# A change to a kernel

A Trainium2 kernel in Tile for eight cores. Each change is traced through the code before it is run; then its result is given, and at the end why.

## The inputs

From the reference program:

~~~python
D_MODEL = 2048
BATCH = 1
SEQ = 512
DEPTH = 1
CTX_LEN = 256
GRID_W = 64
D_MIX = D_MODEL
W_CONV = D_MIX // 2
W_LRU = D_MIX - W_CONV
N_CONV_GROUPS = 16
N_LRU_HEADS = 16
LRU_HEAD_DIM = W_LRU // N_LRU_HEADS
CONV_A_WIDTH = 3
CONV_A_LEFT = 1
CONV_B_WIDTH = 4
CONV_B_LEFT = 2
LRU_C = 8.0
N_DIR = 2
D_IN_PROJ = 4 * W_CONV + 2 * W_LRU
EPS = 1e-6
kernel_name = "hybrid_conv_rglru_parallel_heads_dit"
_drawn_inputs = setup_float32
def setup_float32(seed: int = 0) -> dict:
    key = jax.random.key(0)
    ks = jax.random.split(key, 20)
    f = jnp.float32
    nrm = lambda k, s, sc: jax.random.normal(k, s, f) * sc
    a0 = jax.random.uniform(ks[17], (DEPTH, N_DIR, W_LRU), f, 0.9, 0.999)
    s = a0 ** (1.0 / LRU_C)
    lru_lambda = jnp.log(s) - jnp.log1p(-s)
    return {
        "x": nrm(ks[0], (BATCH, SEQ, D_MODEL), 1.0),
        "c": nrm(ks[1], (BATCH, D_MODEL), 1.0),
        "ctx": nrm(ks[2], (BATCH, CTX_LEN, D_MODEL), 1.0),
        "c_ctx": nrm(ks[3], (D_MODEL,), 1.0),
        "norm_g": 1.0 + nrm(ks[4], (DEPTH, D_MODEL), 0.02),
        "w_ada": nrm(ks[5], (DEPTH, D_MODEL, 3 * D_MODEL), 0.5 * D_MODEL ** -0.5),
        "b_ada": nrm(ks[6], (DEPTH, 3 * D_MODEL), 0.02),
        "w_in": nrm(ks[7], (DEPTH, D_MODEL, D_IN_PROJ), D_MODEL ** -0.5),
        "w_conv_a": nrm(ks[8], (DEPTH, CONV_A_WIDTH, W_CONV), CONV_A_WIDTH ** -0.5),
        "w_conv_b": nrm(ks[9], (DEPTH, CONV_B_WIDTH, W_LRU), CONV_B_WIDTH ** -0.5),
        "b_conv_b": nrm(ks[10], (DEPTH, W_LRU), 0.02),
        "lru_wa": nrm(ks[11], (DEPTH, N_DIR, N_LRU_HEADS, LRU_HEAD_DIM, LRU_HEAD_DIM), LRU_HEAD_DIM ** -0.5),
        "lru_ba": nrm(ks[12], (DEPTH, N_DIR, W_LRU), 0.02),
        "lru_wx": nrm(ks[13], (DEPTH, N_DIR, N_LRU_HEADS, LRU_HEAD_DIM, LRU_HEAD_DIM), LRU_HEAD_DIM ** -0.5),
        "lru_bx": nrm(ks[14], (DEPTH, N_DIR, W_LRU), 0.02),
        "lru_lambda": lru_lambda,
        "w_out": nrm(ks[15], (DEPTH, D_MIX, D_MODEL), D_MIX ** -0.5),
        "final_g": 1.0 + nrm(ks[16], (D_MODEL,), 0.02),
    }
def setup_float32(seed=0):
    import zlib
    import numpy as np
    out = dict(_drawn_inputs(seed))
    spreads = {}
    factors = {'norm_g': 5.216,
     'lru_ba': 200.0,
     'lru_bx': 200.0,
     'final_g': 22.976,
     'ctx': 48.584,
     'c_ctx': 64.0,
     'b_conv_b': 64.0,
     'lru_lambda': 24.328,
     'w_conv_b': 7.345,
     'lru_wa': 8.0,
     'lru_wx': 8.0}
    for name, (base, spread) in spreads.items():
        noise = np.random.default_rng([zlib.crc32(name.encode()), seed]).standard_normal(out[name].shape)
        drawn = base * np.exp(spread * noise) if base else spread * noise
        out[name] = __import__('jax').numpy.asarray(drawn.astype(out[name].dtype))
    for name, factor in factors.items():
        out[name] = (out[name] * factor).astype(out[name].dtype)
    return out
def setup_inputs():
    return {k: jnp.asarray(v).astype(jnp.bfloat16) for k, v in setup_float32(0).items()}
~~~

## The kernel

This version passes the check below.

~~~python
import concourse.bass as bass
from concourse import mybir
from concourse.libnrt import CoreAddress, get_dma_mask_from_physical, logical_to_physical_core_id
from concourse.masks import make_identity
from concourse.replica_groups import get_cc_xor_peer_info
BF = mybir.dt.bfloat16
F32 = mybir.dt.float32
ACT = mybir.ActivationFunctionType
ALU = mybir.AluOpType
ALL = ("core_a", "core_b", "hbm")
COLS = ("hbm", "core_a", "core_b")
GROUPS = [list(range(8))]
EPS = 1e-6
POOL = [mybir.EngineType.Pool]
def input_shard_spec():
    return {
        "x": (None, None, "hbm"),
        "ctx": (None, None, "hbm"),
        "norm_g": (None, COLS),
        "w_in": (None, "hbm", None),
        "w_conv_a": (None, None, ALL),
        "w_conv_b": (None, None, ALL),
        "b_conv_b": (None, ALL),
        "lru_wa": (None, None, ALL, None, None),
        "lru_wx": (None, None, ALL, None, None),
        "lru_ba": (None, None, ALL),
        "lru_bx": (None, None, ALL),
        "lru_lambda": (None, None, ALL),
        "w_out": (None, None, COLS),
        "final_g": (COLS,),
    }
def physical(arm, rank):
    return logical_to_physical_core_id(arm.logical - arm.logical % 8 + rank, arm.node_id_4)
def kernel(tc, ins, outs):
    nc = tc.nc
    out = outs[0]
    with (
        tc.sbuf_pool(name="sb", bufs=1) as sb,
        tc.psum_pool(name="ps", bufs=1) as ps,
        tc.manual_schedule(),
    ):
        V, A, G, T = nc.vector, nc.scalar, nc.gpsimd, nc.tensor
        dma = nc.sync.dma_start
        def after(inst, other):
            tc.add_manual_dep(
                inst.ins, other.ins.name, mybir.DependencyInfo(mybir.DependencyClass.Sync, mybir.DependencyReason.DATA), reason="pace the loads"
            )
            return inst
        xt = [sb.tile([128, 1024], BF, name=f"xt{i}") for i in range(6)]
        crow = sb.tile([128, 2, 16], BF, name="crow")
        def xload(i):
            src = ins["x"][0, 128 * i : 128 * i + 128, :] if i < 4 else ins["ctx"][0, 128 * i - 512 : 128 * i - 384, :]
            return dma(out=xt[i][:], in_=src)
        wssf = sb.tile([128, 16, 2, 129], F32, name="wss")
        wss = wssf[:].bitcast(BF)
        rfinf = wssf[:].rearrange("p k s c -> p (k s) c")
        rfin = rfinf.bitcast(BF)
        rss = sb.tile([128, 6], F32, name="rss")
        allS = sb.tile([128, 8, 4], F32, name="allS")
        allH = sb.tile([128, 8, 4], F32, name="allH")
        rv_ = {s: sb.tile([128, 512], BF, name=f"rv{s}") for s in range(6)}
        rvc = sb.tile([128, 256], BF, name="rvc")
        rbias = sb.tile([128, 2], F32, name="rbias")
        yall = [sb.tile([128, 8, 512], BF, name="yall0"), sb.tile([128, 8, 512], BF, name="yall1")]
        G.memset(wssf[:, :, 0, 128:129], 0.0)
        prow = sb.tile([50, 128], BF, name="prow")
        lam = sb.tile([2, 128], BF, name="lam")
        xload(0)
        dma(out=xt[1][:, 0:512], in_=ins["x"][0, 128:256, 0:512])
        dma(out=crow[:, 0, :], in_=ins["c"][0, :].rearrange("(p k) -> p k", k=16))
        ident = sb.tile([128, 128], BF, name="ident")
        make_identity(nc, ident[:])
        G.dma_start(out=crow[:, 1, :], in_=ins["c_ctx"][:].rearrange("(p k) -> p k", k=16))
        G.dma_start(out=prow[0:2, :], in_=ins["norm_g"][0, :].rearrange("(j p) -> j p", p=128))
        dma(out=lam[:], in_=ins["lru_lambda"][0])
        dma(out=prow[2:50, :], in_=ins["b_ada"][0, :].rearrange("(j p) -> j p", p=128))
        prow2 = sb.tile([12, 128], BF, name="prow2")
        adav = ins["w_ada"][0, :, :].rearrange("(p k) c -> p k c", k=16)
        wgt = sb.tile([128, 16, 256], BF, name="wsc", tag="wgt")
        pidA = A.partition_id()
        colA = (pidA % 2) * 1024 + (pidA // 2) * 256
        for k0, k1 in ((0, 8), (8, 16)):
            A.dma_start(out=wgt[:, k0:k1, :], in_=adav[:, k0:k1, bass.ds(colA + 2048, 256)])
        pid = nc.sync.partition_id()
        jS = pid // 2
        colS = (pid % 2) * 1024 + jS * 256
        dma(out=xt[1][:, 512:1024], in_=ins["x"][0, 128:256, 512:1024])
        for i in range(2, 4):
            xload(i)
        win = [sb.tile([128, 8, 256], BF, name=f"win{s}", tag=f"win{s}") for s in range(6)]
        wv = ins["w_in"][0, :, :].rearrange("(k p) c -> p k c", p=128)
        def winload(s, k0=0, k1=8):
            return dma(out=win[s][:, k0:k1, :], in_=wv[:, k0:k1, bass.ds(jS * 256 + 1024 * s, 256)])
        winload(4, 0, 4)
        dma(out=prow2[0:2, :], in_=ins["lru_ba"][0])
        dma(out=prow2[2:4, :], in_=ins["lru_bx"][0])
        dma(out=prow2[4:7, :], in_=ins["w_conv_a"][0])
        dma(out=prow2[7:11, :], in_=ins["w_conv_b"][0])
        dma(out=prow2[11:12, :], in_=ins["b_conv_b"][:, :])
        pidV = V.partition_id()
        halfV = pidV % 2
        colV = halfV * 8 + (pidV // 2) * 2
        colX = (pidV // 2) * 256
        with tc.collective(
            replica_groups=GROUPS,
            shared_outs=[t[:] for t in (rss, allS, allH, rvc, rbias, *yall, *rv_.values(), wssf)],
            sems=20,
        ) as cc:
            def pair_send(dst, src, sem):
                for arm in tc.SwitchCoreId(POOL, n=128):
                    peer = get_cc_xor_peer_info(arm.logical, 1, node_id_4=arm.node_id_4)
                    cc.remote_dma(dst, src, remote_sem=cc.sems[sem], pid=peer.peer_pid, routing_id=peer.peer_routing_id, dma_engine_mask=peer.peer_dma_mask)
                cc.wait_inc(cc.sems[sem], 16, acquire=[dst])
            def allgather(dst, src, sem):
                inc = cc.remote_dma_broadcast_einops(dst, src, remote_sem=cc.sems[sem], repeat="R p f -> S p R f")
                cc.wait_inc(cc.sems[sem], inc, acquire=[dst])
            ones = sb.tile([128, 128], BF, name="ones")
            G.memset(ones[:], 1.0)
            eps = sb.tile([128, 1], F32, name="eps")
            G.memset(eps[:], EPS)
            mhalf = sb.tile([128, 6], F32, name="mhalf")
            G.memset(mhalf[:], -0.5)
            wbd = sb.tile([128, 2, 2, 128], BF, name="wbd")
            G.memset(wbd[:], 0.0)
            vl = sb.tile([128, 8, 67], BF, name="vl")
            vc = sb.tile([128, 259], BF, name="vc")
            G.memset(vl[:], 0.0)
            G.memset(vc[:], 0.0)
            tmask = sb.tile([12, 64], BF, name="tmask")
            G.memset(tmask[:], 1.0)
            for base, cm, st_ in ((-9, 1, 1), (72, -1, -1), (-7, 1, 0), (10, -1, 0)):
                G.affine_select(out=tmask[:], in_=tmask[:], pattern=[[st_, 64]], compare_op=ALU.is_ge, fill=0.0, base=base, channel_multiplier=cm)
            cu = sb.tile([128, 8, 66], BF, name="cu")
            G.memset(cu[:], 0.0)
            G.memset(wssf[:, :, 1, :], 0.0)
            junk = sb.tile([128, 1], F32, name="junk")
            sqa = sb.tile([128, 1024], BF, name="sqa")
            sqv = sb.tile([128, 1024], BF, name="sqv")
            ss = sb.tile([128, 6], F32, name="ss")
            rs = sb.tile([128, 6], F32, name="rs")
            def sumsq(i):
                if i not in (0, 1, 5):
                    return A.activation(sqa[:], xt[i][:], ACT.Square, accum_out=ss[:, i : i + 1])
                return V.scalar_tensor_tensor(sqv[:], xt[i][:], 1.0, xt[i][:], op0=ALU.mult, op1=ALU.mult, accum_out=ss[:, i : i + 1])
            def rstd(lo, hi):
                V.tensor_add(rs[:, lo:hi], ss[:, lo:hi], rss[:, lo:hi])
                V.tensor_scalar(rs[:, lo:hi], rs[:, lo:hi], 1.0 / 2048, EPS, op0=ALU.mult, op1=ALU.add)
                G.tensor_tensor(rs[:, lo:hi], rs[:, lo:hi], mhalf[:, lo:hi], op=ALU.pow)
            def bank(name, tag="B"):
                return ps.tile([128, 512], F32, name=name, tag=tag, bufs=4)
            warm = bank("warm")
            def spin(n):
                for _ in range(n):
                    T.matmul(warm[:].rearrange("p (a b) -> p a b", a=4), ident[:], ident[:].unsqueeze(1).broadcast_to([128, 4, 128]), start=True, stop=True)
            th = sb.tile([128, 2, 16], F32, name="th")
            sc2 = sb.tile([128, 16, 2], BF, name="sc2")
            ch = sb.tile([128, 2, 16], F32, name="ch")
            prm = sb.tile([128, 2], F32, name="prm")
            bad = sb.tile([128, 3, 2], F32, name="bad")
            b1 = sb.tile([128, 2], F32, name="b1")
            sp = sb.tile([128, 2], F32, name="sp")
            m4 = sb.tile([128, 2], F32, name="m4")
            p2 = sb.tile([128, 2], F32, name="p2")
            b1p = sb.tile([128, 2], F32, name="b1p")
            ppl = ps.tile([128, 52], BF, name="ppl", tag="B", bufs=4)
            ppr, plam = ppl[:, 0:50], ppl[:, 50:52]
            tpk = [ps.tile([128, 2, 512], BF, name=f"tpk{m}", tag="A", bufs=4) for m in range(4)]
            ms = sb.tile([128, 2, 2], F32, name="ms")
            msh = sb.tile([128, 2, 2], F32, name="msh")
            def ada(w, pa):
                for j in range(2):
                    for k in range(16):
                        last = T.matmul(pa[:, j, :], w[:, k, 128 * j : 128 * j + 128], sc2[:, k, :], start=(k == 0), stop=(k == 15))
                return last
            def xtrans(i):
                for k in range(8):
                    T.transpose(tpk[k // 2][:, k % 2, 128 * i : 128 * i + 128], xt[i][:, 128 * k : 128 * k + 128], ident[:])
            pa = [ps.tile([128, 2], F32, name=f"pa{j}", tag="B", bufs=4) for j in range(2)]
            pidT = T.partition_id()
            own = (pidT % 2) * 128
            oth = 128 - own
            colT = (pidT // 2) * 256
            spin(2)
            xtrans(0)
            spin(4)
            T.transpose(plam, lam[:], ident[0:2, 0:2])
            T.transpose(ppr, prow[:], ident[0:50, 0:50])
            A.activation(th[:], crow[:], ACT.Tanh, scale=0.5)
            A.activation(sp[:], plam, ACT.Softplus, scale=-1.0)
            A.activation(junk[:], eps[:], ACT.Tanh)
            sumsq(0)
            V.tensor_scalar(ch[:], crow[:], 0.5, None, op0=ALU.mult)
            for v in range(2):
                V.scalar_tensor_tensor(sc2[:, :, v], th[:, v, :], 1.0, ch[:, v, :], op0=ALU.add, op1=ALU.mult)
            V.tensor_copy(prm[:], ppr[:, 0:2])
            V.tensor_copy(bad[:], ppr[:, 2:50].rearrange("p (s q) -> p s q", s=3)[:, :, bass.ds(colV, 2)])
            V.tensor_scalar_add(b1[:], bad[:, 1, :], 1.0)
            V.tensor_mul(b1p[:], b1[:], prm[:])
            V.tensor_scalar_mul(m4[:], sp[:], -4.0)
            V.tensor_scalar_mul(p2[:], sp[:], 2.0)
            for k in range(16):
                if k == 8:
                    spin(5)
                for j in range(2):
                    lastpa = T.matmul(pa[j][:], wgt[:, k, 128 * j : 128 * j + 128], sc2[:, k, :], start=(k == 0), stop=(k == 15))
            A.activation(ms[:, 1, :], pa[1][:], ACT.Identity, scale=prm[:, 1:2], bias=b1p[:, 1:2])
            V.tensor_scalar(ms[:, 0, :], pa[0][:], b1[:, 0:1], prm[:, 0:1], op0=ALU.add, op1=ALU.mult)
            allgather(allS[:], ms[:].rearrange("p a b -> p (a b)"), 10)
            after(winload(4, 4, 8), lastpa)
            xload(4)
            xload(5)
            sumsq(1)
            for i in range(1, 4):
                xtrans(i)
            prq = sb.tile([128, 12], F32, name="prq")
            wt = sb.tile([128, 64], F32, name="wt")
            wtl = sb.tile([128, 2, 64], F32, name="wtl")
            hb = sb.tile([128, 4], F32, name="hb")
            wah = sb.tile([128, 3], F32, name="wah")
            dgb = sb.tile([128, 4, 128], BF, name="dgb")
            dga = sb.tile([128, 3, 128], BF, name="dga")
            wb = lambda j: prq[:, 7 + j : 8 + j]
            bcv = prq[:, 11:12]
            sumsq(2)
            sown = sb.tile([128, 4, 4], F32, name="sown")
            shown = sb.tile([128, 4, 4], F32, name="shown")
            half = lambda t: t[:].rearrange("p (j h) f -> p j h f", h=2)[:, :, bass.ds(halfV, 1), :].rearrange("p j h f -> p j (h f)")
            V.tensor_copy(sown[:], half(allS))
            sq3 = sumsq(3)
            pair_send(rss[:, 0:4], ss[:, 0:4], 0)
            scl = lambda t, k, v: t[:, k // 2, (k % 2) * 2 + v : (k % 2) * 2 + v + 1]
            hT = sb.tile([128, 8, 512], BF, name="hT")
            hT2 = sb.tile([128, 8, 512], BF, name="hT2")
            hTc = sb.tile([128, 8, 256], BF, name="hTc")
            for k in range(8):
                if k < 6:
                    V.tensor_scalar_mul(hT[:, k, :], tpk[k // 2][:, k % 2, :], scl(sown, k, 0))
                else:
                    A.activation(hT[:, k, :], tpk[k // 2][:, k % 2, :], ACT.Identity, scale=scl(sown, k, 0))
            def pmm(p, s, off, x, lo, n, last=True, ks=(0, 1, 2, 3, 4, 5, 6, 7), first=True):
                for k in ks:
                    T.matmul(p[:, 0:n], win[s][:, k, bass.ds(off, 128)], x[:, k, lo : lo + n], start=(first and k == ks[0]), stop=(k == ks[-1] and last))
            def fold(p, src, n=512):
                T.matmul(p[:, 0:n], ident[:], src, start=False, stop=True)
            def proj(s, off, x=None, last=True, **kw):
                p = bank(f"p{s}")
                pmm(p, s, off, hT2 if x is None else x, 0, 512, last, **kw)
                return p
            sn = {s: sb.tile([128, 512], BF, name=f"sn{s}") for s in range(6)}
            snc = sb.tile([128, 256], BF, name="snc")
            r8 = lambda ap: ap.rearrange("p (a b) -> p a b", a=8)
            after(dma(out=wss[:, 0:8, 0, 0:256], in_=adav[:, 0:8, bass.ds(colS, 256)]), sq3)
            dma(out=wss[:, 8:16, 0, 0:256], in_=adav[:, 8:16, bass.ds(colS, 256)])
            w5 = winload(5)
            pvp = proj(4, oth, hT, ks=(0, 1, 2, 3, 6, 4, 7, 5))
            ppr2 = ps.tile([128, 12], BF, name="ppr2", tag="B", bufs=4)
            T.transpose(ppr2[:], prow2[:], ident[0:12, 0:12])
            pwt = ps.tile([128, 64], F32, name="pwt", tag="B", bufs=4)
            T.matmul(pwt[:], prow2[:], tmask[:], start=True, stop=True)
            rstd(0, 4)
            V.tensor_copy(prq[:], ppr2[:])
            V.tensor_copy(wt[:], pwt[:])
            V.tensor_scalar_mul(hb[:], prq[:, 0:4], 0.5)
            V.tensor_scalar_mul(wah[:], prq[:, 4:7], 0.5)
            sumsq(4)
            ev4 = A.activation(sn[4][:], pvp[:], ACT.Identity)
            pair_send(rv_[4][:], sn[4][:], 2)
            dR = sb.tile([128, 6, 128], BF, name="dR")
            for i in range(4):
                V.tensor_scalar_mul(dR[:, i, :], ident[:], rs[:, i : i + 1])
            after(w5, sumsq(5))
            for j in range(2):
                G.tensor_scalar(dgb[:, j, :], ident[:], wb(j), None, op0=ALU.mult)
            pair_send(rss[:, 4:6], ss[:, 4:6], 1)
            for j in range(2, 4):
                G.tensor_scalar(dgb[:, j, :], ident[:], wb(j), None, op0=ALU.mult)
            tpc = [ps.tile([128, 4, 256], BF, name=f"tpc{m}", tag="A", bufs=4) for m in range(2)]
            for i in range(2):
                for k in range(8):
                    T.transpose(tpc[k // 4][:, k % 4, 128 * i : 128 * i + 128], xt[4 + i][:, 128 * k : 128 * k + 128], ident[:])
            pvo = bank("pvo")
            pmm(pvo, 4, own, hT, 0, 512, last=False, ks=(0, 1, 2, 3))
            pR = bank("pR", "A")
            T.matmul(pR[:], ones[:], dR[:, 0:4, :].rearrange("p a b -> p (a b)"), start=True, stop=True)
            pmm(pvo, 4, own, hT, 0, 512, last=False, ks=(4, 5, 6, 7), first=False)
            Rb = sb.tile([128, 768], BF, name="Rb")
            for k in range(4):
                V.tensor_scalar_mul(hTc[:, k, :], tpc[0][:, k, :], scl(sown, k, 1))
                A.activation(hTc[:, 4 + k, :], tpc[1][:, k, :], ACT.Identity, scale=scl(sown, 4 + k, 1))
                if k == 1:
                    A.activation(Rb[:, 0:512], pR[:], ACT.Identity)
            for k in range(4):
                V.tensor_mul(hT2[:, k, :], hT[:, k, :], Rb[:, 0:512])
                if k == 1:
                    rstd(4, 6)
            pah = ps.tile([128, 2, 2], F32, name="pah", tag="A", bufs=4)
            ada(wss[:, :, 0, :], pah)
            for j in range(2):
                lastmod = V.tensor_scalar(msh[:, j, :], pah[:, j, :], bad[:, 0, j : j + 1], None, op0=ALU.add)
            allgather(allH[:], msh[:].rearrange("p a b -> p (a b)"), 11)
            after(winload(3, 0, 4), lastmod)
            G.tensor_mul(hT2[:, 7, :], hT[:, 7, :], Rb[:, 0:512])
            fold(pvo, rv_[4][:])
            for i in (4, 5):
                V.tensor_scalar_mul(dR[:, i, :], ident[:], rs[:, i : i + 1])
            pcx = bank("pcx", "A")
            pmm(pcx, 4, oth, hTc, 0, 256)
            after(winload(3, 4, 8), A.activation(snc[:], pcx[:, 0:256], ACT.Identity))
            for h in range(2):
                for w, nm in enumerate(("lru_wa", "lru_wx")):
                    dma(out=wbd[64 * h : 64 * h + 64, :, w, 64 * h : 64 * h + 64], in_=ins[nm][0, :, h].rearrange("d i j -> i d j"))
            pair_send(rvc[:], snc[:], 5)
            pcv = bank("pcv", "A")
            pmm(pcv, 4, own, hTc, 0, 256)
            for k in (4, 5):
                V.tensor_mul(hT2[:, k, :], hT[:, k, :], Rb[:, 0:512])
            pRc = bank("pRc", "A")
            T.matmul(pRc[:, 0:256], ones[:], dR[:, 4:6, :].rearrange("p a b -> p (a b)"), start=True, stop=True)
            V.tensor_copy(shown[:], half(allH))
            shb = sb.tile([128, 8, 2], BF, name="shb")
            V.tensor_copy(shb[:].rearrange("p a v -> p (a v)"), shown[:].rearrange("p a b -> p (a b)"))
            def shift(k):
                if k in (4, 5, 6, 7):
                    A.activation(hT2[:, k, :], hT2[:, k, :], ACT.Identity, bias=scl(shown, k, 0))
                else:
                    (G if k == 3 else V).tensor_scalar(hT2[:, k, :], hT2[:, k, :], scl(shown, k, 0), None, op0=ALU.add)
            pbias = ps.tile([128, 2, 2], F32, name="pbias", tag="A", bufs=4)
            for m in range(2):
                for k in range(8):
                    T.matmul(pbias[:, m, :], win[4][:, k, 128 * m : 128 * m + 128], shb[:, k, :], start=(k == 0), stop=(k == 7))
            bsb = sb.tile([128, 2, 2], F32, name="bsb")
            V.tensor_mul(hT2[:, 6, :], hT[:, 6, :], Rb[:, 0:512])
            vcf = sb.tile([128, 256], F32, name="vcf")
            shift(0)
            shift(4)
            A.activation(Rb[:, 512:768], pRc[:, 0:256], ACT.Identity)
            shift(1)
            shift(3)
            V.tensor_copy(bsb[:, 1, :], pbias[:, bass.ds(1 - halfV, 1), :].rearrange("p a b -> p (a b)"))
            bcp = V.tensor_copy(bsb[:, 0, :], pbias[:, bass.ds(halfV, 1), :].rearrange("p a b -> p (a b)"))
            pair_send(rbias[:], bsb[:, 1, :], 4)
            shift(5)
            V.tensor_tensor(vl[:, :, 2:66], r8(pvo[:]), r8(Rb[:, 0:512]), op=ALU.mult)
            V.tensor_add(vcf[:], pcv[:, 0:256], rvc[:])
            btot = sb.tile([128, 2], F32, name="btot")
            V.tensor_add(btot[:], bsb[:, 0, :], rbias[:])
            V.tensor_mul(vc[:, 2:258], vcf[:], Rb[:, 512:768])
            V.tensor_scalar(wtl[:, 0, :], wt[:], btot[:, 0:1], bcv, op0=ALU.mult, op1=ALU.add)
            shift(6)
            shift(7)
            shift(2)
            for j in range(3):
                G.tensor_scalar(dga[:, j, :], ident[:], wah[:, j : j + 1], None, op0=ALU.mult)
            wgt = sb.tile([128, 16, 256], BF, name="wgt", tag="wgt")
            after(dma(out=wgt[:], in_=adav[:, :, bass.ds(colS + 4096, 256)]), bcp)
            pqp = bank("pqp")
            pmm(pqp, 5, oth, hT2, 0, 512, last=False, ks=(0, 4, 1, 5))
            pcl = bank("pcl", "A")
            for j in range(4):
                T.matmul(r8(pcl[:]), dgb[:, j, :], vl[:, :, j : j + 64], start=(j == 0), stop=(j == 3))
            pcc = bank("pcc", "A")
            for j in range(4):
                T.matmul(pcc[:, 0:256], dgb[:, j, :], vc[:, j : j + 256], start=(j == 0), stop=(j == 3))
            pmm(pqp, 5, oth, hT2, 0, 512, last=False, ks=(6, 2, 3), first=False)
            xb = sb.tile([128, 1024], BF, name="xb")
            V.tensor_tensor(r8(xb[:, 256:768]), r8(pcl[:]), wtl[:, 0, :].unsqueeze(1).broadcast_to([128, 8, 64]), op=ALU.add)
            V.tensor_scalar(wtl[:, 1, :], wt[:], btot[:, 1:2], bcv, op0=ALU.mult, op1=ALU.add)
            V.tensor_scalar(xb[:, 0:256], pcc[:, 0:256], wtl[:, 1, 32:33], None, op0=ALU.add)
            V.tensor_add(xb[:, 0:2], pcc[:, 0:2], wtl[:, 1, 0:2])
            V.tensor_add(xb[:, 254:256], pcc[:, 254:256], wtl[:, 1, 62:64])
            G.tensor_copy(xb[:, 768:1024], xb[:, 0:256])
            tg = [[sb.tile([128, 768], F32, name=f"tg{d}{w}") for w in range(2)] for d in range(2)]
            def gates(lat, d):
                lo_x, n = (256, 512) if lat else (0, 256)
                for w in range(2):
                    pg = bank("pg", "A")
                    T.matmul(pg[:, 0:n], wbd[:, d, w, :], xb[:, lo_x : lo_x + n], start=True, stop=True)
                    lo = (256 if d == 0 else 0) if lat else (0 if d == 0 else 512)
                    A.activation(tg[d][w][:, lo : lo + n], pg[:, 0:n], ACT.Tanh, scale=0.5, bias=hb[:, 2 * w + d : 2 * w + d + 1])
            gates(True, 0)
            pmm(pqp, 5, oth, hT2, 0, 512, ks=(7,), first=False)
            gates(False, 0)
            ev5 = V.tensor_copy(sn[5][:], pqp[:])
            pair_send(rv_[5][:], sn[5][:], 3)
            wout = sb.tile([128, 16, 256], BF, name="wout")
            wov = ins["w_out"][0, :, :].rearrange("(q p) c -> p q c", p=128)
            after(dma(out=wout[:, 8:16, :], in_=wov[:, 8:16, :]), ev5)
            dma(out=wout[:, 0:8, :], in_=wov[:, 0:8, :])
            for i in (1, 2, 0):
                winload(i)
            fgb = sb.tile([128, 256], BF, name="fgb")
            dma(out=fgb[:], in_=ins["final_g"][:].partition_broadcast(128))
            qn = sb.tile([128, 512], F32, name="qn")
            tq = sb.tile([128, 512], F32, name="tq")
            qs = sb.tile([128, 512], BF, name="qs")
            av = [sb.tile([128, 768], F32, name=f"av{d}") for d in range(2)]
            tau = [sb.tile([128, 768], F32, name=f"tau{d}") for d in range(2)]
            st = [sb.tile([128, 768], BF, name=f"st{d}") for d in range(2)]
            bv = [sb.tile([128, 768], BF, name=f"bv{d}") for d in range(2)]
            ix = [sb.tile([128, 768], BF, name=f"ix{d}") for d in range(2)]
            hv = [sb.tile([128, 768], BF, name=f"hv{d}") for d in range(2)]
            def decay(d):
                A.activation(av[d][:], tg[d][0][:], ACT.Exp, scale=m4[:, d : d + 1], bias=m4[:, d : d + 1])
                A.activation(tau[d][:], tg[d][0][:], ACT.Tanh, scale=p2[:, d : d + 1], bias=p2[:, d : d + 1])
                V.scalar_tensor_tensor(ix[d][:], tg[d][1][:], 1.0, xb[:, 256 * d : 256 * d + 768], op0=ALU.add, op1=ALU.mult)
                V.scalar_tensor_tensor(ix[d][:], av[d][:], 1.0, ix[d][:], op0=ALU.add, op1=ALU.mult)
            def drive(d):
                (G if d else V).tensor_mul(bv[d][:], ix[d][:], st[d][:])
            def scan(d):
                o = slice(None) if d == 0 else slice(None, None, -1)
                V.tensor_tensor_scan(hv[d][:, o], av[d][:, o], bv[d][:, o], 0.0, op0=ALU.mult, op1=ALU.add)
            gcol = sb.tile([128, 2], F32, name="gcol")
            dg = sb.tile([128, 2, 128], BF, name="dg")
            gtb = sb.tile([128, 256], BF, name="gtb")
            tgg = sb.tile([128, 512], F32, name="tgg")
            gs = sb.tile([128, 512], F32, name="gs")
            cs = sb.tile([128, 512], BF, name="cs")
            yb = sb.tile([128, 512], BF, name="yb")
            def gate_fold(lo, hi):
                for q in range(lo, hi):
                    G.tensor_mul(wout[:, q, :], wout[:, q, :], gtb[:])
            decay(0)
            pqo = proj(5, own)
            pgc = ps.tile([128, 2], F32, name="pgc", tag="B", bufs=4)
            for j in range(2):
                for k in range(16):
                    T.matmul(pgc[:, j : j + 1], wgt[:, k, 128 * j : 128 * j + 128], sc2[:, k, 0:1], start=(k == 0), stop=(k == 15))
            V.tensor_add(gcol[:], pgc[:], bad[:, 2, :])
            for j in range(2):
                V.tensor_scalar_mul(dg[:, j, :], ident[:], gcol[:, j : j + 1])
            gates(True, 1)
            gates(False, 1)
            pgp = bank("pgp")
            pmm(pgp, 3, oth, hT2, 0, 512, last=False, ks=(0, 1))
            pgr = ps.tile([128, 256], F32, name="pgr", tag="A", bufs=4)
            T.matmul(pgr[:], ones[:], dg[:].rearrange("p a b -> p (a b)"), start=True, stop=True)
            V.tensor_copy(gtb[:], pgr[:])
            V.tensor_add(qn[:], pqo[:], rv_[5][:])
            pmm(pgp, 3, oth, hT2, 0, 512, ks=(2, 3, 4, 5, 6, 7), first=False)
            decay(1)
            V.tensor_copy(sn[3][:], pgp[:])
            gate_fold(8, 13)
            pair_send(rv_[3][:], sn[3][:], 6)
            for d in range(2):
                A.activation(st[d][:], tau[d][:], ACT.Sqrt, scale=0.0625)
            gate_fold(13, 16)
            drive(1)
            A.activation(tq[:], qn[:], ACT.Tanh, scale=0.5)
            pcp = proj(1, oth)
            A.activation(sn[1][:], pcp[:], ACT.Identity)
            pair_send(rv_[1][:], sn[1][:], 7)
            pup = proj(2, oth)
            A.activation(sn[2][:], pup[:], ACT.Identity)
            pair_send(rv_[2][:], sn[2][:], 8)
            pbp = proj(0, oth)
            A.activation(sn[0][:], pbp[:], ACT.Identity)
            pair_send(rv_[0][:], sn[0][:], 9)
            pgo = proj(3, own)
            drive(0)
            scan(0)
            scan(1)
            gsum = sb.tile([128, 512], F32, name="gsum")
            V.scalar_tensor_tensor(qs[:], tq[:], 1.0, qn[:], op0=ALU.add, op1=ALU.mult)
            V.tensor_add(yb[:], hv[0][:, 256:768], hv[1][:, 0:512])
            V.tensor_mul(yb[:], yb[:], qs[:])
            pco_ = proj(1, own)
            hs = lambda t: slice(256 * t, 256 * t + 256)
            allgather(yall[1][:], yb[:], 12)
            V.tensor_add(gsum[:], pgo[:], rv_[3][:])
            A.activation(tgg[:], gsum[:], ACT.Tanh, scale=0.5)
            A.activation(junk[:], eps[:], ACT.Sqrt)
            V.tensor_add(cs[:], pco_[:], rv_[1][:])
            gate_fold(0, 8)
            V.scalar_tensor_tensor(gs[:], tgg[:], 1.0, gsum[:], op0=ALU.add, op1=ALU.mult)
            r4 = lambda ap: ap.rearrange("p (a b) -> p a b", a=4)
            ya = [sb.tile([128, 256], BF, name=f"ya{t}") for t in range(2)]
            bg = sb.tile([128, 512], BF, name="bg")
            su = sb.tile([128, 512], F32, name="su")
            sbb = sb.tile([128, 512], F32, name="sbb")
            for t in range(2):
                puo = bank("puo")
                pmm(puo, 2, own, hT2, 256 * t, 256)
                pbo = bank("pbo")
                pmm(pbo, 0, own, hT2, 256 * t, 256)
                ct = cu[:, 4 * t : 4 * t + 4, :]
                V.tensor_add(su[:, hs(t)], puo[:, 0:256], rv_[2][:, hs(t)])
                V.tensor_tensor(ct[:, :, 1:65], r4(su[:, hs(t)]), r4(cs[:, hs(t)]), op=ALU.mult)
                pz = bank("pz")
                for j in range(3):
                    T.matmul(r4(pz[:, 0:256]), dga[:, j, :], ct[:, :, j : j + 64], start=(j == 0), stop=(j == 2))
                V.tensor_add(sbb[:, hs(t)], pbo[:, 0:256], rv_[0][:, hs(t)])
                V.tensor_mul(bg[:, hs(t)], sbb[:, hs(t)], gs[:, hs(t)])
                V.tensor_mul(ya[t][:], pz[:, 0:256], bg[:, hs(t)])
                allgather(yall[0][:, :, hs(t)], ya[t][:], 13 + t)
            osbf = sb.tile([128, 4, 129], F32, name="osb")
            osb = osbf[:].bitcast(BF)
            sqo = sb.tile([128, 256], BF, name="sqo")
            po = [ps.tile([128, 256], F32, name=f"po{i}", tag="A", bufs=4) for i in range(4)]
            def out_b(i):
                if i == 3:
                    T.matmul(po[i][:], ident[:], xt[i][:, bass.ds(colT, 256)], start=True, stop=False)
                for r in range(8):
                    T.matmul(po[i][:], yall[1][:, r, 128 * i : 128 * i + 128], wout[:, 8 + r, :], start=(i < 3 and r == 0), stop=False)
            def out_a(i):
                for r in range(8):
                    T.matmul(po[i][:], yall[0][:, r, 128 * i : 128 * i + 128], wout[:, r, :], start=False, stop=(r == 7))
            xo = [sb.tile([128, 256], F32, name=f"xo{i}") for i in range(3)]
            tot = sb.tile([128, 4], F32, name="tot")
            fin = [sb.tile([128, 8, 256], BF, name=f"fin{i}", tag=f"win{(4, 5, 3, 1)[i]}") for i in range(4)]
            def ship(i):
                res = po[i]
                if i < 3:
                    res = xo[i]
                    V.tensor_add(res[:], po[i][:], xt[i][:, bass.ds(colX, 256)])
                A.activation(sqo[:], res[:], ACT.Square, accum_out=osbf[:, i, 128:129])
                V.tensor_mul(osb[:, i, 0:256], res[:], fgb[:])
                for arm in tc.SwitchCoreId(POOL, n=128):
                    me = arm.logical % 8
                    dst = physical(arm, 0)
                    addr = CoreAddress.from_physical(dst)
                    slot = (me % 2) * 4 + me // 2
                    cc.remote_dma(
                        rfinf[:, 8 * i + slot, :],
                        osbf[:, i, :],
                        remote_sem=cc.sems[15 + i],
                        pid=addr.pnc,
                        routing_id=addr.rid,
                        dma_engine_mask=get_dma_mask_from_physical(physical(arm, me), dst),
                    )
                    if me == 0:
                        total = sum(bin(get_dma_mask_from_physical(physical(arm, r), dst)).count("1") for r in range(8))
                        cc.wait_inc(cc.sems[15 + i], total, acquire=[rfinf[:, 8 * i : 8 * i + 8, :]])
            def finish(i, between=None):
                V.tensor_reduce(
                    tot[:, i : i + 1], rfinf[:, 8 * i : 8 * i + 8, 128:129].rearrange("p a b -> p (a b)"), axis=mybir.AxisListType.X, op=ALU.add
                )
                A.activation(tot[:, i : i + 1], tot[:, i : i + 1], ACT.Sqrt, scale=1.0 / 2048, bias=eps[:])
                V.reciprocal(tot[:, i : i + 1], tot[:, i : i + 1])
                n = 4 if i == 3 else 2
                w = 8 // n
                for e in range(n):
                    V.tensor_scalar_mul(fin[i][:, w * e : w * e + w, :], rfin[:, 8 * i + w * e : 8 * i + w * e + w, 0:256], tot[:, i : i + 1])
                    dma(out=out[0, 128 * i : 128 * i + 128, 256 * w * e : 256 * w * e + 256 * w], in_=fin[i][:, w * e : w * e + w, :].rearrange("p a b -> p (a b)"))
                    if e == 0 and between is not None:
                        ship(between)
            out_b(0)
            out_b(1)
            out_a(0)
            ship(0)
            out_a(1)
            ship(1)
            out_b(2)
            out_a(2)
            ship(2)
            out_b(3)
            out_a(3)
            finish(0, 3)
            finish(1)
            finish(2)
            finish(3)
~~~

## The check

Each version is built for the chip and then run in the instruction-level simulator with its race detector on. The run must end, and the outputs must be finite and agree with the reference within bounds. A version can fail by a data race, a semaphore race, a deadlock, NaN or inf, wrong values, a read of memory that it has not written, or a refusal by the build. The simulator fills memory that was never written with NaN and refuses most reads of bytes that still belong to an earlier tile. Tile gives a tile its slot at its first write; tiles of one tag take their slots in the order in which the code first writes them, while other ready work may be reordered; a deadlock over slots is found when the kernel is built.

## Change 1, to the kernel above

~~~diff
--- before.py
+++ after.py
@@ -51,7 +51,7 @@
         def xload(i):
             src = ins["x"][0, 128 * i : 128 * i + 128, :] if i < 4 else ins["ctx"][0, 128 * i - 512 : 128 * i - 384, :]
             return dma(out=xt[i][:], in_=src)
-        wssf = sb.tile([128, 16, 2, 129], F32, name="wss")
+        wssf = sb.tile([128, 16, 2, 130], F32, name="wss")
         wss = wssf[:].bitcast(BF)
         rfinf = wssf[:].rearrange("p k s c -> p (k s) c")
         rfin = rfinf.bitcast(BF)
@@ -62,7 +62,7 @@
         rvc = sb.tile([128, 256], BF, name="rvc")
         rbias = sb.tile([128, 2], F32, name="rbias")
         yall = [sb.tile([128, 8, 512], BF, name="yall0"), sb.tile([128, 8, 512], BF, name="yall1")]
-        G.memset(wssf[:, :, 0, 128:129], 0.0)
+        G.memset(wssf[:, :, 0, 128:130], 0.0)
         prow = sb.tile([50, 128], BF, name="prow")
         lam = sb.tile([2, 128], BF, name="lam")
         xload(0)
@@ -226,14 +226,12 @@
             shown = sb.tile([128, 4, 4], F32, name="shown")
             half = lambda t: t[:].rearrange("p (j h) f -> p j h f", h=2)[:, :, bass.ds(halfV, 1), :].rearrange("p j h f -> p j (h f)")
             V.tensor_copy(sown[:], half(allS))
-            sq3 = sumsq(3)
-            pair_send(rss[:, 0:4], ss[:, 0:4], 0)
             scl = lambda t, k, v: t[:, k // 2, (k % 2) * 2 + v : (k % 2) * 2 + v + 1]
             hT = sb.tile([128, 8, 512], BF, name="hT")
             hT2 = sb.tile([128, 8, 512], BF, name="hT2")
             hTc = sb.tile([128, 8, 256], BF, name="hTc")
             for k in range(8):
-                if k < 6:
+                if k < 5:
                     V.tensor_scalar_mul(hT[:, k, :], tpk[k // 2][:, k % 2, :], scl(sown, k, 0))
                 else:
                     A.activation(hT[:, k, :], tpk[k // 2][:, k % 2, :], ACT.Identity, scale=scl(sown, k, 0))
@@ -249,22 +247,24 @@
             sn = {s: sb.tile([128, 512], BF, name=f"sn{s}") for s in range(6)}
             snc = sb.tile([128, 256], BF, name="snc")
             r8 = lambda ap: ap.rearrange("p (a b) -> p a b", a=8)
+            sq3 = sumsq(3)
+            pair_send(rss[:, 0:4], ss[:, 0:4], 0)
             after(dma(out=wss[:, 0:8, 0, 0:256], in_=adav[:, 0:8, bass.ds(colS, 256)]), sq3)
             dma(out=wss[:, 8:16, 0, 0:256], in_=adav[:, 8:16, bass.ds(colS, 256)])
             w5 = winload(5)
-            pvp = proj(4, oth, hT, ks=(0, 1, 2, 3, 6, 4, 7, 5))
+            pvp = proj(4, oth, hT, ks=(0, 5, 1, 2, 6, 3, 7, 4))
             ppr2 = ps.tile([128, 12], BF, name="ppr2", tag="B", bufs=4)
             T.transpose(ppr2[:], prow2[:], ident[0:12, 0:12])
             pwt = ps.tile([128, 64], F32, name="pwt", tag="B", bufs=4)
             T.matmul(pwt[:], prow2[:], tmask[:], start=True, stop=True)
-            rstd(0, 4)
             V.tensor_copy(prq[:], ppr2[:])
             V.tensor_copy(wt[:], pwt[:])
             V.tensor_scalar_mul(hb[:], prq[:, 0:4], 0.5)
             V.tensor_scalar_mul(wah[:], prq[:, 4:7], 0.5)
-            sumsq(4)
+            rstd(0, 4)
             ev4 = A.activation(sn[4][:], pvp[:], ACT.Identity)
             pair_send(rv_[4][:], sn[4][:], 2)
+            sumsq(4)
             dR = sb.tile([128, 6, 128], BF, name="dR")
             for i in range(4):
                 V.tensor_scalar_mul(dR[:, i, :], ident[:], rs[:, i : i + 1])
@@ -279,10 +279,9 @@
                 for k in range(8):
                     T.transpose(tpc[k // 4][:, k % 4, 128 * i : 128 * i + 128], xt[4 + i][:, 128 * k : 128 * k + 128], ident[:])
             pvo = bank("pvo")
-            pmm(pvo, 4, own, hT, 0, 512, last=False, ks=(0, 1, 2, 3))
+            pmm(pvo, 4, own, hT, 0, 512, last=False)
             pR = bank("pR", "A")
             T.matmul(pR[:], ones[:], dR[:, 0:4, :].rearrange("p a b -> p (a b)"), start=True, stop=True)
-            pmm(pvo, 4, own, hT, 0, 512, last=False, ks=(4, 5, 6, 7), first=False)
             Rb = sb.tile([128, 768], BF, name="Rb")
             for k in range(4):
                 V.tensor_scalar_mul(hTc[:, k, :], tpc[0][:, k, :], scl(sown, k, 1))
@@ -384,10 +383,10 @@
             pair_send(rv_[5][:], sn[5][:], 3)
             wout = sb.tile([128, 16, 256], BF, name="wout")
             wov = ins["w_out"][0, :, :].rearrange("(q p) c -> p q c", p=128)
-            after(dma(out=wout[:, 8:16, :], in_=wov[:, 8:16, :]), ev5)
-            dma(out=wout[:, 0:8, :], in_=wov[:, 0:8, :])
+            dma(out=wout[:, 8:16, :], in_=wov[:, 8:16, :])
             for i in (1, 2, 0):
                 winload(i)
+            dma(out=wout[:, 0:8, :], in_=wov[:, 0:8, :])
             fgb = sb.tile([128, 256], BF, name="fgb")
             dma(out=fgb[:], in_=ins["final_g"][:].partition_broadcast(128))
             qn = sb.tile([128, 512], F32, name="qn")
@@ -421,6 +420,7 @@
                     G.tensor_mul(wout[:, q, :], wout[:, q, :], gtb[:])
             decay(0)
             pqo = proj(5, own)
+            gates(True, 1)
             pgc = ps.tile([128, 2], F32, name="pgc", tag="B", bufs=4)
             for j in range(2):
                 for k in range(16):
@@ -428,15 +428,14 @@
             V.tensor_add(gcol[:], pgc[:], bad[:, 2, :])
             for j in range(2):
                 V.tensor_scalar_mul(dg[:, j, :], ident[:], gcol[:, j : j + 1])
-            gates(True, 1)
             gates(False, 1)
             pgp = bank("pgp")
-            pmm(pgp, 3, oth, hT2, 0, 512, last=False, ks=(0, 1))
+            pmm(pgp, 3, oth, hT2, 0, 512, last=False, ks=(0, 1, 2))
             pgr = ps.tile([128, 256], F32, name="pgr", tag="A", bufs=4)
             T.matmul(pgr[:], ones[:], dg[:].rearrange("p a b -> p (a b)"), start=True, stop=True)
             V.tensor_copy(gtb[:], pgr[:])
             V.tensor_add(qn[:], pqo[:], rv_[5][:])
-            pmm(pgp, 3, oth, hT2, 0, 512, ks=(2, 3, 4, 5, 6, 7), first=False)
+            pmm(pgp, 3, oth, hT2, 0, 512, ks=(3, 4, 5, 6, 7), first=False)
             decay(1)
             V.tensor_copy(sn[3][:], pgp[:])
             gate_fold(8, 13)
@@ -492,28 +491,37 @@
                 V.tensor_mul(bg[:, hs(t)], sbb[:, hs(t)], gs[:, hs(t)])
                 V.tensor_mul(ya[t][:], pz[:, 0:256], bg[:, hs(t)])
                 allgather(yall[0][:, :, hs(t)], ya[t][:], 13 + t)
-            osbf = sb.tile([128, 4, 129], F32, name="osb")
+            osbf = sb.tile([128, 4, 130], F32, name="osb")
             osb = osbf[:].bitcast(BF)
             sqo = sb.tile([128, 256], BF, name="sqo")
-            po = [ps.tile([128, 256], F32, name=f"po{i}", tag="A", bufs=4) for i in range(4)]
+            po = [ps.tile([128, 256], F32, name=f"po{i}", tag="A", bufs=4) for i in range(3)]
+            ph = [ps.tile([128, 128], F32, name=f"ph{e}", tag=("A", "B")[e], bufs=4) for e in range(2)]
             def out_b(i):
-                if i == 3:
-                    T.matmul(po[i][:], ident[:], xt[i][:, bass.ds(colT, 256)], start=True, stop=False)
-                for r in range(8):
-                    T.matmul(po[i][:], yall[1][:, r, 128 * i : 128 * i + 128], wout[:, 8 + r, :], start=(i < 3 and r == 0), stop=False)
+                if i < 3:
+                    for r in range(8):
+                        T.matmul(po[i][:], yall[1][:, r, 128 * i : 128 * i + 128], wout[:, 8 + r, :], start=(r == 0), stop=False)
             def out_a(i):
-                for r in range(8):
-                    T.matmul(po[i][:], yall[0][:, r, 128 * i : 128 * i + 128], wout[:, r, :], start=False, stop=(r == 7))
+                if i < 3:
+                    for r in range(8):
+                        T.matmul(po[i][:], yall[0][:, r, 128 * i : 128 * i + 128], wout[:, r, :], start=False, stop=(r == 7))
+                    return
+                for e in range(2):
+                    T.matmul(ph[e][:], ident[:], xt[i][:, bass.ds(colT + 128 * e, 128)], start=True, stop=False)
+                    for b in (1, 0):
+                        for r in range(8):
+                            T.matmul(ph[e][:], yall[b][:, r, 128 * i : 128 * i + 128], wout[:, 8 * b + r, 128 * e : 128 * e + 128], start=False, stop=(b == 0 and r == 7))
             xo = [sb.tile([128, 256], F32, name=f"xo{i}") for i in range(3)]
             tot = sb.tile([128, 4], F32, name="tot")
             fin = [sb.tile([128, 8, 256], BF, name=f"fin{i}", tag=f"win{(4, 5, 3, 1)[i]}") for i in range(4)]
             def ship(i):
-                res = po[i]
                 if i < 3:
-                    res = xo[i]
-                    V.tensor_add(res[:], po[i][:], xt[i][:, bass.ds(colX, 256)])
-                A.activation(sqo[:], res[:], ACT.Square, accum_out=osbf[:, i, 128:129])
-                V.tensor_mul(osb[:, i, 0:256], res[:], fgb[:])
+                    V.tensor_add(xo[i][:], po[i][:], xt[i][:, bass.ds(colX, 256)])
+                    A.activation(sqo[:], xo[i][:], ACT.Square, accum_out=osbf[:, i, 128:129])
+                    V.tensor_mul(osb[:, i, 0:256], xo[i][:], fgb[:])
+                else:
+                    for e in range(2):
+                        A.activation(sqo[:, 128 * e : 128 * e + 128], ph[e][:], ACT.Square, accum_out=osbf[:, i, 128 + e : 129 + e])
+                        V.tensor_mul(osb[:, i, 128 * e : 128 * e + 128], ph[e][:], fgb[:, 128 * e : 128 * e + 128])
                 for arm in tc.SwitchCoreId(POOL, n=128):
                     me = arm.logical % 8
                     dst = physical(arm, 0)
@@ -530,19 +538,17 @@
                     if me == 0:
                         total = sum(bin(get_dma_mask_from_physical(physical(arm, r), dst)).count("1") for r in range(8))
                         cc.wait_inc(cc.sems[15 + i], total, acquire=[rfinf[:, 8 * i : 8 * i + 8, :]])
-            def finish(i, between=None):
+            def total(i):
                 V.tensor_reduce(
-                    tot[:, i : i + 1], rfinf[:, 8 * i : 8 * i + 8, 128:129].rearrange("p a b -> p (a b)"), axis=mybir.AxisListType.X, op=ALU.add
+                    tot[:, i : i + 1], rfinf[:, 8 * i : 8 * i + 8, 128 : 130 if i == 3 else 129].rearrange("p a b -> p a b"), axis=mybir.AxisListType.XY, op=ALU.add
                 )
                 A.activation(tot[:, i : i + 1], tot[:, i : i + 1], ACT.Sqrt, scale=1.0 / 2048, bias=eps[:])
+            def inverse(i):
                 V.reciprocal(tot[:, i : i + 1], tot[:, i : i + 1])
-                n = 4 if i == 3 else 2
+            def store(i, e, n=2):
                 w = 8 // n
-                for e in range(n):
-                    V.tensor_scalar_mul(fin[i][:, w * e : w * e + w, :], rfin[:, 8 * i + w * e : 8 * i + w * e + w, 0:256], tot[:, i : i + 1])
-                    dma(out=out[0, 128 * i : 128 * i + 128, 256 * w * e : 256 * w * e + 256 * w], in_=fin[i][:, w * e : w * e + w, :].rearrange("p a b -> p (a b)"))
-                    if e == 0 and between is not None:
-                        ship(between)
+                V.tensor_scalar_mul(fin[i][:, w * e : w * e + w, :], rfin[:, 8 * i + w * e : 8 * i + w * e + w, 0:256], tot[:, i : i + 1])
+                dma(out=out[0, 128 * i : 128 * i + 128, 256 * w * e : 256 * w * e + 256 * w], in_=fin[i][:, w * e : w * e + w, :].rearrange("p a b -> p (a b)"))
             out_b(0)
             out_b(1)
             out_a(0)
@@ -551,10 +557,22 @@
             ship(1)
             out_b(2)
             out_a(2)
+            total(0)
             ship(2)
-            out_b(3)
+            inverse(0)
+            store(0, 0)
             out_a(3)
-            finish(0, 3)
-            finish(1)
-            finish(2)
-            finish(3)
+            ship(3)
+            total(1)
+            store(0, 1)
+            inverse(1)
+            store(1, 0)
+            total(2)
+            store(1, 1)
+            inverse(2)
+            store(2, 0)
+            store(2, 1)
+            total(3)
+            inverse(3)
+            for e in range(4):
+                store(3, e, 4)
~~~

### Trace

1. The diff, hunk by hunk:
 - `wssf` goes from 129 to 130 F32 columns; its views and the memset (128:130) follow.
 - `sumsq(3)` and `pair_send(rss[:, 0:4], ss[:, 0:4], 0)` move below the `hT` loop; ACT takes k=5 from VectorE.
 - The `pvp` k order changes; `rstd(0, 4)` and `sumsq(4)` move later.
 - The `pvo` chain is no longer split around `pR`.
 - `wout` loses its `ev5` dependency and its second half loads after `win[0..2]`.
 - `gates(True, 1)` moves ahead of `pgc`; `pgp` splits 3+5.
 - `osbf` becomes [128, 4, 130]; row block 3 uses two PSUM tiles `ph` (tags A and B).
 - `finish` splits into `total`, `inverse`, `store`, in a new order.

2. Layout of `wssf`. As BF it is [128, 16, 2, 260]. The `w_ada` loads fill BF 0:256, which is F32 columns 0..127 of plane 0; the memset fills 128 and 129; `G.memset(wssf[:, :, 1, :], 0.0)` fills plane 1. All 130 columns are written. Growth is 16·2·4 = 128 bytes per partition, plus 16 for `osbf`.

3. Does moving `pair_send` 0 make a cycle? ACT runs `sumsq(2)`, hT 5..7, `sumsq(3)`, `ev4`, `sumsq(4)`. hT 5..7 need `sown`, from allgather 10, which precedes send 0 on Pool. VectorE reaches `rstd(0, 4)` after the `ppr2` and `pwt` copies; those follow `pvp` on TensorE, which needs only hT. The Pool pow then runs before send 2. On SP, `w5` waits for `sumsq(5)`, whose `xt[5]` was loaded earlier in that queue. The wait graph runs one way.

4. The `pvp` order (0, 5, 1, 2, 6, 3, 7, 4) names each k once; `start` falls on 0 and `stop` on 4. `pvo` starts at k=0 and stays open until `fold`. `pR` is the seventh of the A tiles after tpk0..3 and tpc0..1, so it takes a slot freed by an earlier A tile; the tpk tiles are read by k=0..4 (VectorE) and k=5..7 (ACT), all before it. Accumulation remains whole, in separate banks.

5. `wout` without `ev5`: the tile has its own name and a first write there, so the dependency only paced it. `gate_fold(8, 13)` reads the first half, `gate_fold(0, 8)` the second, both after the loads in code. `gates(True, 1)` needs `xb` and `wbd`, ready earlier, and A slots that prior Tanh reads release; `pgc` is in B. `pgp` runs k=0,1,2 with start at 0, then 3..7 with `first=False`. These close.

6. PSUM for `ph`. Tag A takes po0, po1, po2, ph[0]: four slots. Tag B ends puo, pbo, pz, puo, pbo, pz, ph[1]; four before ph[1] is the first pz, consumed by `ya[0]`. For e=0 the identity matmul starts the group, then b=1 r=0..7 and b=0 r=0..7, with stop at the last. `wout[:, 8 * b + r, ...]` gives 8..15 for `yall[1]` and 0..7 for `yall[0]`, matching the earlier pairing.

7. Python names: `ship` assigns `total = sum(...)`, local to `ship`; the function `total` in the kernel scope is untouched. `tensor_reduce` over XY takes [128, 8, 1] for i<3 and [128, 8, 2] for i=3 to [128, 1].

8. Who writes each column of `osbf` before it is sent? The send reads `osbf[:, i, :]`, now 130 columns, 520 bytes per partition.
 - i=3: `V.tensor_mul(osb[:, i, 128 * e : 128 * e + 128], ...)` writes BF 0:256 over e=0,1, and `accum_out=osbf[:, i, 128 + e : 129 + e]` writes columns 128 and 129. Complete.
 - i=0: `V.tensor_mul(osb[:, i, 0:256], xo[i][:], fgb[:])` writes F32 columns 0..127; `accum_out=osbf[:, i, 128:129]` writes column 128. Column 129 has no writer.
 - i=1 and i=2 take the same branch, with the same gap.

9. Could another line fill column 129? The memset at the top names `wssf`, the destination tile, not `osbf`. `osbf` has tag "osb" alone, is created after the `ya` loop, and no memset names it. Under the 129-column layout every sent column had a writer; under the new one four bytes per partition do not, for three of four row blocks. The slot belongs to no earlier tile of its tag, so the bytes are never-written ones, held as NaN by the simulator.

10. Does the value reach the result? On core 0 the send puts it in `rfinf[:, 8 * i + slot, 129]`. `total(i)` reads `128 : 130 if i == 3 else 129`, so for i<3 only column 128; `store` reads BF 0:256, columns 0..127. For i=3 slots 24..31 receive both real sums. The arithmetic stays finite. The remaining event is the DMA's own source read, which the check names as a failure: a read of memory that the version has not written.

11. The tail order: `total(0)` sits on VectorE after `ship(1)`, and its wait on semaphore 15 is on Pool inside `ship(0)`. Core 0 waits there for all eight senders, which need nothing from core 0 after the allgathers. On cores 1..7 the reduction reads zeros from the memsets in columns 128:130. `inverse` follows the ACT Sqrt through `tot`. `store(3, e, 4)` covers slots 2e..2e+1 for e=0..3. No cycle appears.

12. Weighing: the reordering, PSUM slots and semaphores close. One fault stands on every schedule and every core: the sends of blocks 0, 1 and 2 read the unwritten column 129 of `osbf`, met first in `ship(0)`. The doubt is whether a DMA that merely carries those bytes is refused, since no later instruction consumes them. The forecast is a failed check by a read of never-written memory.

Verdict before the run: it reads memory that it has not written, or goes out of bounds (chance of passing: 25 in 100).

### Result

The version read memory that it had not written, or went out of bounds.

~~~text
concourse.bass_interp.WorkerFailure: Worker process crashed during simulation: 1 (exit code 1), 2 (exit code 1), 3 (exit code 1), 4 (exit code 1), 5 (exit code 1), 6 (exit code 1), 7 (exit code 1), 8 (exit code 1)
Worker 1 raised RuntimeError: Attempt to read data for sbuf tensor osb_2135 (id: 124) accessed memory that's partially uninitialized
(The other workers' errors are in this exception's `raised`, and on stderr.)
~~~

## Trying a fix

Step 8 found it: "sbuf tensor osb_2135" is `osbf`, tile name "osb", and the "partially uninitialized" bytes are column 129 in row blocks 0 to 2. The repair must write that column before the sends; one zero fill after the tile call covers all three.

~~~diff
--- before.py
+++ after.py
@@ -493,4 +493,5 @@
                 allgather(yall[0][:, :, hs(t)], ya[t][:], 13 + t)
             osbf = sb.tile([128, 4, 130], F32, name="osb")
+            G.memset(osbf[:, 0:3, 129:130], 0.0)
             osb = osbf[:].bitcast(BF)
             sqo = sb.tile([128, 256], BF, name="sqo")
~~~

The fill gives column 129 a writer for blocks 0 to 2, before `ship(0)` on Pool; block 3 keeps its two sums. It touches no accumulated column, adds no space and waits on nothing outside Pool. The remaining risk is a fault that the failed read hid, in the reordered tail, the `ph` slots or the XY reduction. These traced clean, so a pass is likely. Chance of passing: 85 in 100.

The patched version passed the check.

The run confirms that writing column 129 clears the refusal (the patched version was not run on a chip). The outputs depend on that column neither before nor after, so the patch quiets the check while the results stay the same; it gives up no part of the change. "must write that column" is too strong: sending 129 columns for blocks 0 to 2 would also avoid the read. Each reordering was run only together with the others.

## Why change 1 failed

The deciding rule, that a version can fail by a read of memory that it has not written, comes from the check. Before the change, the data and the one sum filled all 129 columns sent, so no fill was needed. By the code, a chip would carry stray bytes into columns that nothing reads for blocks 0 to 2; only the checker objects (not run on a chip).

The trace in hindsight. Step 8 decided it by listing the writers of each `osbf` column per branch, and step 9 ruled out the `wssf` memset; step 10 rightly found that the value reaches no output. Step 4's count holds on a recount: 4 + 2 A tiles come before `pR`. Step 3's "needs only hT" leaves out `win[4]`, whose last load waits for `lastpa`, earlier on TensorE; no cycle follows. Step 11 is false where it puts the wait on semaphore 15 "on Pool inside `ship(0)`": `cc.wait_inc` here only declares the count and holds no engine, and on core 0 the later reads of `rfinf[:, 8 * i : 8 * i + 8, :]`, first the `V.tensor_reduce` of `total(0)`, wait for it. Its conclusion that no cycle appears stands. The result settles step 12's doubt: a DMA that merely carries unwritten bytes is refused. Step 3's claim that the wait graph runs one way is borne out in the simulator by the patched version, which keeps that order.

To carry over. When a buffer sent whole is widened for one branch's extra column, list the writers of every sent column in each branch; a memset of the receiving tile does not initialise the source.
